# Output tail: the second half of token tile 0 finished on the Vector engine, plus two spacer tensors around the weight ring

A Trainium2 kernel in raw Bass, reviewed for correctness before it was run.

## The reference

~~~python
import math
import jax, jax.numpy as jnp
from jax import lax
import numpy as np
D_MODEL = 1024
BATCH = 1
SEQ = 256
DEPTH = 1
HEAD_DIM = 64
FOX_HEADS = 8
MOBA_HEADS = 8
FOX_WIDTH = FOX_HEADS * HEAD_DIM
MOBA_WIDTH = MOBA_HEADS * HEAD_DIM
MIX_WIDTH = FOX_WIDTH + MOBA_WIDTH
IN_WIDTH = 4 * FOX_WIDTH + FOX_HEADS + 4 * MOBA_WIDTH
FOX_Q_BLOCK = 128
MOBA_BLOCK = 256
MOBA_TOPK = 3
MOBA_Q_CHUNK = 16
RMS_EPS = 1e-6
kernel_name = "hybrid_fox_moba_block"
def rms_norm(x, g):
    xf = x.astype(jnp.float32)
    y = xf * lax.rsqrt(jnp.mean(xf * xf, axis=-1, keepdims=True) + RMS_EPS)
    return (y * g.astype(jnp.float32)).astype(x.dtype)
def alibi_slopes(n_heads):
    return jnp.asarray(2.0 ** (-8.0 * np.arange(1, n_heads + 1) / n_heads), dtype=jnp.float32)
def split_heads(t, n_heads):
    b, s, _ = t.shape
    return t.reshape(b, s, n_heads, HEAD_DIM).transpose(0, 2, 1, 3)
def merge_heads(t):
    b, h, s, d = t.shape
    return t.transpose(0, 2, 1, 3).reshape(b, s, h * d)
def fox_attention(q, k, v, log_f):
    S = q.shape[2]
    F = jnp.cumsum(log_f, axis=-1)
    scale = HEAD_DIM ** -0.5
    outs = []
    for start in range(0, S, FOX_Q_BLOCK):
        end = start + FOX_Q_BLOCK
        qb = q[:, :, start:end]
        kb = k[:, :, :end]
        vb = v[:, :, :end]
        logits = jnp.einsum('bhtd,bhsd->bhts', qb, kb, preferred_element_type=jnp.float32) * scale
        logits = logits + F[:, :, start:end, None] - F[:, :, None, :end]
        t_pos = jnp.arange(start, end)[:, None]
        s_pos = jnp.arange(end)[None, :]
        logits = jnp.where(s_pos <= t_pos, logits, -jnp.inf)
        p = jax.nn.softmax(logits, axis=-1)
        outs.append(jnp.einsum('bhts,bhsd->bhtd', p.astype(v.dtype), vb))
    return jnp.concatenate(outs, axis=2)
def moba_attention(q, k, v, slopes):
    B, H, S, d = q.shape
    nb = -(-S // MOBA_BLOCK)
    pad = nb * MOBA_BLOCK - S
    kp = jnp.pad(k, ((0, 0), (0, 0), (0, pad), (0, 0)))
    vp = jnp.pad(v, ((0, 0), (0, 0), (0, pad), (0, 0)))
    kblk = kp.reshape(B, H, nb, MOBA_BLOCK, d)
    vblk = vp.reshape(B, H, nb, MOBA_BLOCK, d)
    kmean = jnp.mean(kblk.astype(jnp.float32), axis=3)
    n_sel = min(MOBA_TOPK, nb - 1)
    scale = HEAD_DIM ** -0.5
    n_chunks = S // MOBA_Q_CHUNK
    b_idx = jnp.arange(B)[:, None, None, None]
    h_idx = jnp.arange(H)[None, :, None, None]
    blk_ids = jnp.arange(nb)
    in_blk = jnp.arange(MOBA_BLOCK)
    def chunk_fn(c):
        start = c * MOBA_Q_CHUNK
        qc = lax.dynamic_slice_in_dim(q, start, MOBA_Q_CHUNK, axis=2)
        t_pos = start + jnp.arange(MOBA_Q_CHUNK)
        qblk = start // MOBA_BLOCK
        own_start = qblk * MOBA_BLOCK
        k_own = lax.dynamic_slice_in_dim(kp, own_start, MOBA_BLOCK, axis=2)
        v_own = lax.dynamic_slice_in_dim(vp, own_start, MOBA_BLOCK, axis=2)
        s_own = own_start + in_blk
        dist_own = (t_pos[:, None] - s_own[None, :]).astype(jnp.float32)
        lg_own = jnp.einsum('bhqd,bhkd->bhqk', qc, k_own, preferred_element_type=jnp.float32) * scale
        lg_own = lg_own - slopes[:, None, None] * dist_own
        lg_own = jnp.where(s_own[None, :] <= t_pos[:, None], lg_own, -jnp.inf)
        if n_sel == 0:
            p_own = jax.nn.softmax(lg_own, axis=-1)
            return jnp.einsum('bhqk,bhkd->bhqd', p_own.astype(v.dtype), v_own)
        gate = jnp.einsum('bhqd,bhnd->bhqn', qc.astype(jnp.float32), kmean)
        gate = jnp.where(blk_ids < qblk, gate, -jnp.inf)
        _, sel = lax.top_k(gate, n_sel)
        sel_valid = sel < qblk
        k_sel = kblk[b_idx, h_idx, sel]
        v_sel = vblk[b_idx, h_idx, sel]
        s_sel = sel[..., None] * MOBA_BLOCK + in_blk
        dist_sel = (t_pos[None, None, :, None, None] - s_sel).astype(jnp.float32)
        lg_sel = jnp.einsum('bhqd,bhqnkd->bhqnk', qc, k_sel, preferred_element_type=jnp.float32) * scale
        lg_sel = lg_sel - slopes[None, :, None, None, None] * dist_sel
        lg_sel = jnp.where(sel_valid[..., None], lg_sel, -jnp.inf)
        lg_sel = lg_sel.reshape(B, H, MOBA_Q_CHUNK, n_sel * MOBA_BLOCK)
        p = jax.nn.softmax(jnp.concatenate([lg_sel, lg_own], axis=-1), axis=-1).astype(v.dtype)
        p_sel = p[..., :n_sel * MOBA_BLOCK].reshape(B, H, MOBA_Q_CHUNK, n_sel, MOBA_BLOCK)
        p_own = p[..., n_sel * MOBA_BLOCK:]
        return (jnp.einsum('bhqnk,bhqnkd->bhqd', p_sel, v_sel)
                + jnp.einsum('bhqk,bhkd->bhqd', p_own, v_own))
    outs = lax.map(chunk_fn, jnp.arange(n_chunks))
    return outs.transpose(1, 2, 0, 3, 4).reshape(B, H, S, d)
def setup_inputs(seed: int = 0) -> dict:
    key = jax.random.key(seed)
    kx, k1, k2, k3, k4, k5 = jax.random.split(key, 6)
    x = jax.random.normal(kx, (BATCH, SEQ, D_MODEL), jnp.float32)
    norm_pre_g = 1.0 + 0.02 * jax.random.normal(k1, (DEPTH, D_MODEL), jnp.float32)
    w_in = jax.random.normal(k2, (DEPTH, D_MODEL, IN_WIDTH), jnp.float32) * D_MODEL ** -0.5
    fox_forget_b = jax.random.uniform(k3, (DEPTH, FOX_HEADS), jnp.float32, minval=1.0, maxval=5.0)
    w_out = jax.random.normal(k4, (DEPTH, MIX_WIDTH, D_MODEL), jnp.float32) * MIX_WIDTH ** -0.5
    norm_post_g = 1.0 + 0.02 * jax.random.normal(k5, (DEPTH, D_MODEL), jnp.float32)
    return {"x": x, "norm_pre_g": norm_pre_g, "w_in": w_in, "fox_forget_b": fox_forget_b,
            "w_out": w_out, "norm_post_g": norm_post_g}
def reference(x, norm_pre_g, w_in, fox_forget_b, w_out, norm_post_g):
    sizes = [FOX_WIDTH] * 4 + [FOX_HEADS] + [MOBA_WIDTH] * 4
    offsets = [int(o) for o in np.cumsum(sizes)[:-1]]
    slopes = alibi_slopes(MOBA_HEADS)
    for layer in range(DEPTH):
        h = rms_norm(x, norm_pre_g[layer])
        proj = jnp.einsum('bsd,de->bse', h, w_in[layer])
        q_a, k_a, v_a, g_a, f_a, q_b, k_b, v_b, g_b = jnp.split(proj, offsets, axis=-1)
        log_f = jax.nn.log_sigmoid((f_a + fox_forget_b[layer]).astype(jnp.float32))
        y_a = fox_attention(split_heads(q_a, FOX_HEADS), split_heads(k_a, FOX_HEADS),
                            split_heads(v_a, FOX_HEADS), log_f.transpose(0, 2, 1))
        y_a = merge_heads(y_a) * jax.nn.silu(g_a)
        y_b = moba_attention(split_heads(q_b, MOBA_HEADS), split_heads(k_b, MOBA_HEADS),
                             split_heads(v_b, MOBA_HEADS), slopes)
        y_b = merge_heads(y_b) * jax.nn.silu(g_b)
        y = jnp.einsum('bse,ed->bsd', jnp.concatenate([y_a, y_b], axis=-1), w_out[layer])
        x = x + rms_norm(y, norm_post_g[layer])
    return x
_drawn_inputs = setup_inputs
def setup_inputs(seed=0):
    import zlib
    import numpy as np
    out = dict(_drawn_inputs(seed))
    spreads = {}
    factors = {}
    for name, (base, spread) in spreads.items():
        noise = np.random.default_rng([zlib.crc32(name.encode()), seed]).standard_normal(out[name].shape)
        drawn = base * np.exp(spread * noise) if base else spread * noise
        out[name] = __import__('jax').numpy.asarray(drawn.astype(out[name].dtype))
    for name, factor in factors.items():
        out[name] = (out[name] * factor).astype(out[name].dtype)
    return out
~~~

## The kernel before

This version passed the check below.

Parts that the change does not touch are left out, as marked.

~~~python
from contextlib import ExitStack
import concourse.bass as bass
from concourse import mybir
F32 = mybir.dt.float32
F32R = mybir.dt.float32r
ALU = mybir.AluOpType
ACT = mybir.ActivationFunctionType
P = 128
SEQ = 256
D_MODEL = 1024
HEAD_DIM = 64
HEADS = 8
KT = D_MODEL // P
TT = SEQ // P
PAIRS = 2 * HEADS // 2
FOX_PAIRS = HEADS // 2
QUADS = PAIRS // 2
HALF = D_MODEL // 2
UNIT = 1024
V_UNITS = KT
V_WIDTH = D_MODEL + HEADS
V_PITCH = 1056
V_GROUPS = ((0, HALF), (HALF, HALF + SEQ), (HALF + SEQ, V_WIDTH))
PIECES = (((0, SEQ), (SEQ, HALF), (HALF, HALF + SEQ), (HALF + SEQ, V_WIDTH)), ((0, HALF), (HALF, V_WIDTH)),
          ((0, HALF), (HALF, V_WIDTH)))
PIECED = len(PIECES)
PIECES_BEFORE = (0, 3, 4)
G_UNITS, QK_UNITS = PAIRS, 2 * PAIRS
UNITS = V_UNITS + G_UNITS + QK_UNITS
QK_0 = V_UNITS + G_UNITS
RING = 4
OUT_OWN = 4
OUT_BEHIND = (V_UNITS + 3, V_UNITS + 5, V_UNITS + 11, V_UNITS + 13)
EPS = 1e-6
SCALE = HEAD_DIM ** -0.5
MASKED = -1e32
PARTS = ("hi", "lo")
X_LOADS = ((0, 1), (1, 2), (2, 3), (3, 4), (4, 6), (6, 8))
WARM_UP = 8
N_CONST = 3
PASSES = ((0, 0), (0, 1), (1, 0))
V_PASSES = ((0, 0), (1, 0), (0, 1))
NB = P + SEQ
def hybrid_layer(nc, xt, x, g_pre, w_units, w_f, f_bias, w_out, g_post, out):
    ctx = ExitStack()
    def sb(name, shape, dt=F32):
        return ctx.enter_context(nc.sbuf_tensor(name, shape, dt))
    def sem(name):
        return ctx.enter_context(nc.semaphore(name))
    def slope(n):
        return 2.0 ** (-8.0 * (n + 1) / HEADS)
    with ctx:
        x_t = sb("x_t", [P, KT, SEQ])
        xg = [sb(f"xg_{n}", [P, KT, SEQ], F32R) for n in PARTS]
        h32 = sb("h32", [P, KT, SEQ])
        h = [sb(f"h_{n}", [P, KT, SEQ], F32R) for n in PARTS]
        squares = sb("squares", [P, KT, SEQ])
        gpre_col = sb("gpre_col", [P, KT])
        gpost_row = sb("gpost_row", [P, D_MODEL])
        wf = sb("wf", [P, KT, HEADS])
        row_ssq = sb("row_ssq", [P, HEADS])
        raw = sb("raw", [P, RING, V_PITCH])
        w = [sb(f"w_{n}", [P, RING, V_PITCH], F32R) for n in PARTS]
        wo = [sb(f"wo_{n}", [P, OUT_OWN, D_MODEL], F32R) for n in PARTS]
        v = sb("v", [P, TT, 2 * HEADS, 2, HEAD_DIM], F32R)
        q = [sb(f"q_{n}", [P, 4, SEQ], F32R) for n in PARTS]
        k = [sb(f"k_{n}", [P, 2, SEQ], F32R) for n in PARTS]
        bias = sb("bias", [P, 4, P])
        probs = sb("probs", [P, 4, NB])
        p_t0 = [sb(f"p_t0_{n}", [P, 4, SEQ], F32R) for n in PARTS]
        p_t1 = [sb(f"p_t1_{n}", [P, 4, P], F32R) for n in PARTS]
        gate = sb("gate", [P, PAIRS, SEQ])
        y_parts = sb("y_parts", [P, 4, SEQ])
        ident = sb("ident", [P, P])
        ones = sb("ones", [P, P])
        causal = sb("causal", [P, P])
        dist = sb("dist", [P, SEQ])
        q_scale = sb("q_scale", [P, PAIRS - FOX_PAIRS])
        rrow = sb("rrow", [P, SEQ])
        ms = sb("ms", [P, TT])
        root = sb("root", [P, TT])
        rstd = sb("rstd", [P, TT])
        newton = sb("newton", [P, 2, TT])
        neg_max = sb("neg_max", [P, 8])
        row_sum = sb("row_sum", [P, 8])
        row_inv = sb("row_inv", [P, 8])
        out_sq = sb("out_sq", [P, 5])
        out_ms = sb("out_ms", [P, 3])
        out_half = sb("out_half", [P, TT])
        eps_col = sb("eps_col", [P, 1])
        fb_row = sb("fb_row", [P, HEADS])
        forget = sb("forget", [P, 4, TT, HEADS])
        y = xg
        diag = bias[:, 0:TT, :]
        y32, y_cross = y_parts[:, 0:2, :], y_parts[:, 2:4, :]
        raw_out = [y_parts[:, :, :].rearrange("p a n -> p (a n)"), gpost_row[:, :]]
        decay = squares
        x_nat = x_t[:, :, :].rearrange("p a b -> p (a b)").rearrange("p (t d) -> p t d", t=TT)
        decay_row = probs[0:HEADS, 0, 0:SEQ]
        ones_row = probs[0:HEADS, 1, 0:SEQ]
        junk = squares[:, :, :].rearrange("p a b -> p (a b)").rearrange("p (t d) -> p t d", t=TT)
        x_rows = h32[:, :, :].rearrange("p a b -> p (a b)").rearrange("p (t d) -> p t d", t=TT)
        y_post = x_rows
        decay_dram = nc.dram_tensor("decay_rows_scratch", (HEADS, SEQ), F32, kind="Internal").ap()
        unit_banks = [ctx.enter_context(nc.psum_tensor(f"bank{b}", [P, HALF], F32)) for b in range(2)]
        s_banks = ctx.enter_context(nc.psum_tensor("score_banks", [P, 4, HALF], F32))
        t_banks = ctx.enter_context(nc.psum_tensor("value_banks", [P, 2, HALF], F32))
# ... lines 108 to 114 left out
        pt1_ps = [bank[b][:, :].rearrange("p (a n) -> p a n", a=4) for b in (1, 0, 0, 3)]
        out_groups = [(0, slice(0, HALF), bank[1][:, :]), (0, slice(HALF, D_MODEL), bank[2][:, :]),
                      (1, slice(0, HALF), bank[0][:, :]), (1, slice(HALF, HALF + SEQ), bank[4][:, 0:SEQ]),
                      (1, slice(HALF + SEQ, D_MODEL), bank[5][:, 0:SEQ])]
        head_rows = [slice(0, HEAD_DIM), slice(HEAD_DIM, P)]
        s_g_in, s_fb_in = sem("g_pre_in"), sem("f_bias_in")
        s_x_in = [sem(f"x_in{c}") for c in range(len(X_LOADS))]
        s_gpost_in, s_xnat_in = sem("gpost_in"), sem("x_nat_in")
        s_raw_in = [sem(f"raw_in{s}") for s in range(RING)]
        s_piece_in = [sem(f"first_piece_{c}_in") for c in range(3)]
        s_wf_in, s_wf = sem("w_f_in"), sem("forget_columns")
        s_raw_out_in = [sem(f"raw_out_in{s}") for s in range(2)]
        s_hi, s_lo = sem("unit_hi"), sem("unit_lo")
        s_piece_hi, s_piece_lo = sem("unit_piece_hi"), sem("unit_piece_lo")
        s_used = sem("unit_used")
        s_ohi, s_olo = sem("out_unit_hi"), sem("out_unit_lo")
        s_pool, s_dve = sem("pool_chain"), sem("dve_chain")
        s_ones, s_const = sem("ones"), sem("constants")
        s_xghi, s_xglo = sem("xg_hi"), sem("xg_lo")
        s_xrows_in, s_ssq = [sem(f"x_rows_in{t}") for t in range(TT)], sem("row_squares")
        s_ms, s_log, s_inv_root, s_rstd = sem("mean_square"), sem("log_ready"), sem("inverse_root"), sem("rstd_ready")
        s_diag, s_rbc, s_rrow = sem("diag_ready"), sem("rstd_broadcast"), sem("rrow_ready")
        s_fabs, s_fexp, s_fln = sem("f_abs"), sem("f_exp"), sem("f_ln")
        s_flog, s_ftr = sem("log_forget"), sem("log_forget_transposed")
        s_decay, s_decay_st, s_decay_in = sem("decay_rows"), sem("decay_stored"), sem("decay_in")
        s_h32, s_hhi, s_hlo = sem("h32_ready"), sem("h_hi"), sem("h_lo")
        s_vhi, s_vlo = sem("v_hi"), sem("v_lo")
        s_gmul, s_gate = sem("gate_products"), sem("gates_ready")
        s_qhi, s_qlo = sem("q_hi"), sem("q_lo")
        s_khi, s_klo = sem("k_hi"), sem("k_lo")
        s_qk = sem("scores_ready")
        s_bias = sem("bias_ready")
        s_logits = sem("logits_ready")
        s_exp = sem("exp_done")
        s_inv, s_norm = sem("row_inv_ready"), sem("probs_normed")
        s_pt = sem("probs_transposed")
        s_pthi, s_ptlo = sem("pt_hi"), sem("pt_lo")
        s_pv = sem("pv_ready")
        s_ycross, s_ysum = sem("y_cross_ready"), sem("y_sum_ready")
        s_y, s_yhi, s_ylo = sem("y_ready"), sem("y_hi"), sem("y_lo")
        s_ylo_last = sem("last_y_lo")
        s_group = sem("out_group")
        s_osq, s_oms, s_olog = sem("out_squares"), sem("out_mean_square"), sem("out_log")
        s_ohalf, s_oinv = sem("out_minus_half"), sem("out_inverse_root")
        s_ypost, s_yscaled = sem("y_post_ready"), sem("y_post_scaled")
        s_fin = [[sem(f"fin_ready{t}{c}") for c in range(2)] for t in range(TT)]
        s_yscaled_last, s_last = sem("last_columns_scaled"), sem("fin_last_columns")
        s_stored = sem("stored")
        block = ctx.enter_context(nc.Block())
        @block.sync
        def _(sp):
            def load_x(c):
                lo, hi = X_LOADS[c]
                sp.dma_start(x_t[:, lo:hi, :], xt[:, lo:hi, :]).then_inc(s_x_in[c], 16)
            def load_values(u, lo, hi, landed):
                part = slice(u % 2 * HALF + lo % HALF, u % 2 * HALF + (hi - 1) % HALF + 1)
                units = slice(lo // HALF * (V_UNITS // 2) + u // 2, V_UNITS, V_UNITS // 2)
                n = 1 if hi <= HALF else 2 - lo // HALF
                sp.dma_start(raw[:, u % RING, lo:hi].rearrange("p (a c) -> p a c", a=n),
                             w_units[units, :, part][0:n].rearrange("a p c -> p a c")).then_inc(landed, 16)
            load_x(0)
            load_values(0, 0, SEQ, s_piece_in[0])
            load_values(0, SEQ, HALF, s_piece_in[1])
            load_values(0, HALF, D_MODEL, s_raw_in[0])
            load_x(1)
            load_values(1, 0, HALF, s_piece_in[2])
            load_values(1, HALF, D_MODEL, s_raw_in[1])
            for u in range(2, RING):
                load_x(u)
                load_values(u, 0, D_MODEL, s_raw_in[u])
            def load_unit(r, s):
                sp.wait_ge(s_lo, r * RING + s + 1 - RING)
                sp.dma_start(raw[:, s, 0:UNIT], w_units[r * RING + s]).then_inc(s_raw_in[s], 16)
            def load_out_unit(j):
                if j > 1:
                    sp.wait_ge(s_olo, j - 1)
                sp.dma_start(raw_out[j % 2], w_out[j]).then_inc(s_raw_out_in[j % 2], 16)
            for u in range(RING, V_UNITS):
                if u < len(X_LOADS):
                    load_x(u)
                else:
                    t = u - len(X_LOADS)
# ... lines 197 to 213 left out
            sp.wait_ge(s_h32, KT)
            sp.dma_start(x_nat, x).then_inc(s_xnat_in, 16)
            for t, c in ((0, 0), (0, 1), (1, 0)):
                sp.wait_ge(s_fin[t][c], 1)
                sp.dma_start(out[t, :, c * HALF:(c + 1) * HALF],
                             x_nat[:, t, c * HALF:(c + 1) * HALF]).then_inc(s_stored, 16)
            sp.wait_ge(s_last, 1)
            sp.dma_start(out[1, :, HALF + SEQ:], x_nat[:, 1, HALF + SEQ:]).then_inc(s_stored, 16)
            sp.wait_ge(s_stored, 16 * (2 * TT + 1))
        @block.gpsimd
        def _(pool):
# ... lines 225 to 260 left out
            def fox_bias(i):
                heads, mask = slice(2 * i, 2 * i + 2), causal[:, :].unsqueeze(1).to_broadcast((P, 2, P))
                own = slice(2 * (i % 2), 2 * (i % 2) + 2)
                pool.tensor_tensor(bias[:, own, :], decay[:, heads, 0:P], mask, ALU.add).then_inc(s_bias, 1)
                pool.tensor_tensor(decay[:, heads, P:SEQ], decay[:, heads, P:SEQ], mask, ALU.add).then_inc(s_bias, 1)
            def norm_probs(i):
                pool.wait_ge(s_inv, i + 1)
                b = i % 2
                for t, (lo, hi) in enumerate(((0, P), (P, NB))):
                    own = probs[:, 2 * b:2 * b + 2, lo:hi]
                    pool.tensor_tensor(own, own, row_inv[:, 4 * b + t:4 * b + 4:2].unsqueeze(2).to_broadcast((P, 2, hi - lo)),
                                       ALU.mult).then_inc(s_norm, 1)
            def y_low(d):
                pool.wait_ge(s_yhi, d + 1)
                pool.tensor_tensor(y[1][:, 2 * d:2 * d + 2, :], y32[:, :, :], y[0][:, 2 * d:2 * d + 2, :].bitcast(F32),
                                   ALU.subtract).then_inc(s_ylo, 1)
            pool.wait_ge(s_decay_in, 16)
            fox_bias(0)
            fox_bias(1)
            norm_probs(0)
            pool.wait_ge(s_logits, 4)
            fox_bias(2)
            norm_probs(1)
            pool.wait_ge(s_logits, 8)
            fox_bias(3)
            norm_probs(2)
            norm_probs(3)
            y_low(0)
            norm_probs(4)
            norm_probs(5)
            y_low(1)
            norm_probs(6)
            norm_probs(7)
            y_low(2)
            pool.wait_ge(s_yhi, QUADS)
            pool.tensor_tensor(y[1][:, PAIRS - 2, :], y32[:, 0, :], y[0][:, PAIRS - 2, :].bitcast(F32),
                               ALU.subtract).then_inc(s_ylo, 1)
            pool.wait_ge(s_xnat_in, 16)
            pool.wait_ge(s_yscaled, 1)
            pool.tensor_tensor(x_nat[:, 0, HALF:], x_nat[:, 0, HALF:], y_post[:, 0, HALF:], ALU.add).then_inc(s_fin[0][1], 1)
            pool.wait_ge(s_yscaled_last, 1)
            pool.tensor_tensor(x_nat[:, 1, HALF + SEQ:], x_nat[:, 1, HALF + SEQ:], y_post[:, 1, HALF + SEQ:],
                               ALU.add).then_inc(s_last, 1)
        @block.scalar
        def _(act):
            def unit_high(s, n, used=None, width=UNIT):
                act.wait_ge(s_raw_in[s], n)
                if width == V_WIDTH:
                    act.wait_ge(s_wf, (n // 16 - 1) * RING + s + 1)
                if used is not None:
                    act.wait_ge(s_used, used)
                nc.scalar.activation(w[0][:, s, 0:width], raw[:, s, 0:width], ACT.Copy).then_inc(s_hi, 1)
            def out_unit_high(j):
                act.wait_ge(s_raw_out_in[j % 2], 16 * (j // 2 + 1))
                nc.scalar.activation(wo[0][:, j, :], raw_out[j % 2], ACT.Copy).then_inc(s_ohi, 1)
            act.dma_start(gpre_col[:, :], g_pre).then_inc(s_g_in, 16)
            act.preload_act_table_set("natural_log_exp_and_others")
            act.dma_start(wf[:, :, :], w_f).then_inc(s_wf_in, 16)
            act.wait_ge(s_g_in, 16)
            def row_squares(t):
                nc.scalar.activation(junk[:, t, :], x_rows[:, t, :], ACT.Square,
                                     accum_out=row_ssq[:, t:t + 1]).then_inc(s_ssq, 1)
            def x_high(j):
                nc.scalar.activation(xg[0][:, j, :], x_t[:, j, :], ACT.Copy,
                                     scale=gpre_col[:, j:j + 1]).then_inc(s_xghi, 1)
            for c, (lo, hi) in enumerate(X_LOADS):
                act.wait_ge(s_x_in[c], 16)
                for j in range(lo, hi):
                    x_high(j)
                if c < PIECED:
                    for lo, hi in PIECES[c]:
                        last = hi == V_WIDTH
                        act.wait_ge(s_raw_in[c] if lo >= HALF or c == 2 else s_piece_in[2 * c + lo // SEQ], 16)
                        if last:
                            act.wait_ge(s_wf, c + 1)
                        nc.scalar.activation(w[0][:, c, lo:hi], raw[:, c, lo:hi],
                                             ACT.Copy).then_inc(s_hi if last else s_piece_hi, 1)
                elif c < RING:
                    unit_high(c, 16, width=V_WIDTH)
# ... lines 340 to 348 left out
            act.wait_ge(s_log, 1)
            nc.scalar.activation(newton[:, 0, :], root[:, :], ACT.Exp, scale=-0.5).then_inc(s_inv_root, 1)
            unit_high(3, 32, 4, V_WIDTH)
            unit_high(0, 48, 5)
            unit_high(1, 48, 6)
            def value_high(t, c):
                lo, hi = V_GROUPS[c][0], min(V_GROUPS[c][1], D_MODEL)
                nc.scalar.activation(v[:, t, lo // HEAD_DIM:hi // HEAD_DIM, 0, :],
                                     v_banks[t][c][:, 0:hi - lo].rearrange("p (n d) -> p n d", d=HEAD_DIM),
                                     ACT.Copy, scale=rstd[:, t:t + 1]).then_inc(s_vhi, 1)
            act.wait_ge(s_used, V_UNITS)
            act.wait_ge(s_rstd, 1)
            value_high(0, 0)
            value_high(0, 1)
# ... lines 363 to 369 left out
            act.wait_ge(s_fabs, 1)
            nc.scalar.activation(forget[:, 1, :, :], forget[:, 1, :, :], ACT.Exp, scale=-1.0).then_inc(s_fexp, 1)
            act.wait_ge(s_fexp, 1)
            nc.scalar.activation(forget[:, 2, :, :], forget[:, 1, :, :], ACT.Ln, bias=1.0).then_inc(s_fln, 1)
            for n in range(2):
                unit_high(n, 64, V_UNITS + 1 + n)
                part = slice(n * KT // 2, (n + 1) * KT // 2)
                act.wait_ge(s_h32, (n + 1) * KT // 2)
                nc.scalar.activation(h[0][:, part, :], h32[:, part, :], ACT.Copy).then_inc(s_hhi, 1)
            out_unit_high(1)
            unit_high(2, 64, V_UNITS + 3)
# ... lines 381 to 387 left out
            def probs_high(d):
                for n in range(2):
                    act.wait_ge(s_pt, 2 * d + 1 + n)
                    nc.scalar.activation(p_t0[0][:, 2 * n:2 * n + 2, :], t_ps[:, n, :, :], ACT.Copy).then_inc(s_pthi, 1)
                nc.scalar.activation(p_t1[0][:, :, :], pt1_ps[d], ACT.Copy).then_inc(s_pthi, 1)
            def exps(i):
                for a in range(2):
                    act.wait_ge(s_logits, 4 * i + 2 * a + 2)
                    for t, (lo, hi) in enumerate(((0, P), (P, NB))):
                        own, c = probs[:, 2 * (i % 2) + a, lo:hi], 4 * (i % 2) + 2 * a + t
                        nc.scalar.activation(own, own, ACT.Exp, bias=neg_max[:, c:c + 1], scale=-1.0,
                                             accum_out=row_sum[:, c:c + 1]).then_inc(s_exp, 1)
            def cross_rows(d):
                act.wait_ge(s_pv, 2 * d + 2)
                for a, own in enumerate(head_rows):
                    nc.scalar.activation(y_cross[own, :, :], t_ps[head_rows[1 - a], :, a, :], ACT.Copy).then_inc(s_ycross, 1)
            def y_high(d):
                act.wait_ge(s_y, d + 1)
                nc.scalar.activation(y[0][:, 2 * d:2 * d + 2, :], y32[:, :, :], ACT.Copy).then_inc(s_yhi, 1)
            def last_cross_rows(n):
                act.wait_ge(s_pv, PAIRS - 1 + n)
                for a, own in enumerate(head_rows):
                    nc.scalar.activation(y_cross[own, n, :], t_ps[head_rows[1 - a], n, a, :], ACT.Copy).then_inc(s_ycross, 1)
            def last_y_high(n):
                act.wait_ge(s_y, QUADS + n)
                nc.scalar.activation(y[0][:, PAIRS - 2 + n, :], y32[:, n, :], ACT.Copy).then_inc(s_yhi, 1)
            def query_high(i):
                act.wait_ge(s_used, QK_0 + 1 + 2 * i)
                scale = 1.0 if i < FOX_PAIRS else q_scale[:, i - FOX_PAIRS:i - FOX_PAIRS + 1]
                nc.scalar.activation(q[0][:, i % 4, :], bank[q_bank[i]][:, 0:SEQ], ACT.Copy, scale=scale).then_inc(s_qhi, 1)
            def key_high(i):
                act.wait_ge(s_used, QK_0 + 2 + 2 * i)
                nc.scalar.activation(k[0][:, i % 2, :], bank[k_bank[i]][:, 0:SEQ], ACT.Copy).then_inc(s_khi, 1)
            def gates_silu():
                act.wait_ge(s_gmul, PAIRS)
# ... lines 423 to 461 left out
                exps(2 * d + 1)
                next_high(key_unit(2 * d + 4))
                query_high(2 * d + 3)
                cross_rows(d - 1)
                next_high(query_unit(2 * d + 5))
                key_high(2 * d + 3)
                y_high(d - 1)
                next_high(key_unit(2 * d + 5))
            probs_high(QUADS - 2)
            exps(PAIRS - 2)
            exps(PAIRS - 1)
            cross_rows(QUADS - 2)
            y_high(QUADS - 2)
            probs_high(QUADS - 1)
            for n in range(2):
                last_cross_rows(n)
            for n in range(2):
                last_y_high(n)
            act.wait_ge(s_const, N_CONST)
            def inverse_root(t, n, partial):
                act.wait_ge(s_osq, n + 1)
                nc.scalar.activation(root[:, t:t + 1], out_sq[:, n:n + 1], ACT.Ln, bias=partial,
                                     scale=1.0 / D_MODEL).then_inc(s_olog, 1)
                act.wait_ge(s_olog, t + 1)
                nc.scalar.activation(newton[:, 0, t:t + 1], root[:, t:t + 1], ACT.Exp, scale=-0.5).then_inc(s_oinv, 1)
            def partial_mean(n, src, bias):
                act.wait_ge(s_osq, src + 1)
                nc.scalar.activation(out_ms[:, n:n + 1], out_sq[:, src:src + 1], ACT.Identity, bias=bias,
                                     scale=1.0 / D_MODEL).then_inc(s_oms, 1)
                act.wait_ge(s_oms, n + 1)
            for n, (t, cols, group) in enumerate(out_groups):
                act.wait_ge(s_group, n + 1)
                nc.scalar.activation(junk[:, t, cols], group, ACT.Square, accum_out=out_sq[:, n:n + 1]).then_inc(s_osq, 1)
                if n == 0:
                    partial_mean(0, 0, eps_col[:, 0:1])
                elif n == 1:
                    inverse_root(0, 1, out_ms[:, 0:1])
                    act.wait_ge(s_ypost, 2)
                    act.wait_ge(s_rstd, 2)
                    nc.scalar.activation(y_post[:, 0, HALF:], y_post[:, 0, HALF:], ACT.Copy,
                                         scale=rstd[:, 0:1]).then_inc(s_yscaled, 1)
                elif n == 2:
                    partial_mean(1, 2, eps_col[:, 0:1])
                elif n == 3:
                    partial_mean(2, 3, out_ms[:, 1:2])
                    nc.scalar.activation(out_half[:, 1:2], out_ms[:, 2:3], ACT.Copy, scale=-0.5).then_inc(s_ohalf, 1)
            inverse_root(1, 4, out_ms[:, 2:3])
            act.wait_ge(s_ypost, len(out_groups))
            act.wait_ge(s_rstd, TT + 1)
            nc.scalar.activation(y_post[:, 1, HALF + SEQ:], y_post[:, 1, HALF + SEQ:], ACT.Copy,
                                 scale=rstd[:, 1:2]).then_inc(s_yscaled_last, 1)
            act.wait_ge(s_fin[1][1], 1)
            act.dma_start(out[1, :, HALF:HALF + SEQ], x_nat[:, 1, HALF:HALF + SEQ]).then_inc(s_stored, 16)
        @block.vector
        def _(dve):
            done = [0]
            def link(ins):
                done[0] += 1
                ins.then_inc(s_dve, 1)
                dve.wait_ge(s_dve, done[0])
            def unit_low(s, count, width=UNIT):
                dve.wait_ge(s_hi, count)
                nc.vector.tensor_tensor(w[1][:, s, 0:width], raw[:, s, 0:width], w[0][:, s, 0:width].bitcast(F32),
                                        ALU.subtract).then_inc(s_lo, 1)
            dve.wait_ge(s_g_in, 16)
            def x_low(j):
                dve.wait_ge(s_xghi, j + 1)
                nc.vector.scalar_tensor_tensor(out=xg[1][:, j, :], in0=x_t[:, j, :],
                                               scalar=gpre_col[:, j:j + 1], in1=xg[0][:, j, :].bitcast(F32),
                                               op0=ALU.mult, op1=ALU.subtract).then_inc(s_xglo, 1)
            for c, (lo, hi) in enumerate(X_LOADS):
                for j in range(lo, hi):
                    x_low(j)
                if c < PIECED:
                    for g, (lo, hi) in enumerate(PIECES[c]):
                        last = hi == V_WIDTH
                        dve.wait_ge(s_hi if last else s_piece_hi, c + 1 if last else PIECES_BEFORE[c] + g + 1)
                        nc.vector.tensor_tensor(w[1][:, c, lo:hi], raw[:, c, lo:hi], w[0][:, c, lo:hi].bitcast(F32),
# ... lines 540 to 543 left out
            dve.wait_ge(s_ssq, TT)
            nc.vector.tensor_scalar(ms[:, :], row_ssq[:, 0:TT], 1.0 / D_MODEL, EPS, ALU.mult, ALU.add).then_inc(s_ms, 1)
            dve.wait_ge(s_inv_root, 1)
            inv, step = newton[:, 0, :], newton[:, 1, :]
            link(nc.vector.tensor_tensor(step, inv, inv, ALU.mult))
            link(nc.vector.tensor_tensor(step, step, ms[:, :], ALU.mult))
            link(nc.vector.tensor_scalar(step, step, -0.5, 1.5, ALU.mult, ALU.add))
            nc.vector.tensor_tensor(rstd[:, :], inv, step, ALU.mult).then_inc(s_rstd, 1)
            dve.wait_ge(s_rstd, 1)
            dve.wait_ge(s_const, N_CONST)
            for t in range(TT):
                nc.vector.tensor_scalar(diag[:, t, :], ident[:, :], rstd[:, t:t + 1], None, ALU.mult).then_inc(s_diag, 1)
            unit_low(3, 8, V_WIDTH)
            unit_low(0, 9)
# ... lines 558 to 569 left out
            def value_low(n, t, c):
# ... lines 571 to 573 left out
                nc.vector.scalar_tensor_tensor(out=v[:, t, heads, 1, :],
                                               in0=v_banks[t][c][:, 0:hi - lo].rearrange("p (n d) -> p n d", d=HEAD_DIM),
                                               scalar=rstd[:, t:t + 1], in1=v[:, t, heads, 0, :].bitcast(F32),
                                               op0=ALU.mult, op1=ALU.subtract).then_inc(s_vlo, 1)
            def gate_product(u):
# ... lines 579 to 596 left out
            for t in range(TT):
                last = nc.vector.scalar_tensor_tensor(out=z[:, t, :], in0=v_banks[t][2][:, SEQ:SEQ + HEADS],
                                                      scalar=rstd[:, t:t + 1], in1=fb_row[:, :],
                                                      op0=ALU.mult, op1=ALU.add)
            link(last)
            link(nc.vector.tensor_scalar(size, z, -1.0, None, ALU.mult))
# ... lines 603 to 618 left out
            nc.vector.tensor_tensor_scan(decay_row, ones_row, f_ps[0:HEADS, 0:SEQ], 0.0,
                                         ALU.mult, ALU.add).then_inc(s_decay, 1)
            out_unit_low(0)
            unit_low(2, 15)
# ... lines 623 to 638 left out
            def row_logits(i):
# ... lines 640 to 642 left out
                for a in range(2):
                    n = 2 * (i % 2) + a
                    if i < FOX_PAIRS:
                        biases, scale = (bias[:, n, :], decay[:, 2 * i + a, :]), SCALE
                    else:
                        biases, scale = (dist[:, P:SEQ], dist[:, :]), slope(2 * (i - FOX_PAIRS) + a)
                    for t, (lo, hi) in enumerate(((0, P), (P, NB))):
                        c = 2 * n + t
                        nc.vector.tensor_tensor_reduce(out=probs[:, n, lo:hi], in0=s_ps[:, n, lo:hi], in1=biases[t],
                                                       scale=-scale, scalar=3.0e38, op0=ALU.add, op1=ALU.min,
                                                       accum_out=neg_max[:, c:c + 1]).then_inc(s_logits, 1)
            def row_inverses(i):
# ... lines 655 to 671 left out
            def gated(d):
# ... lines 673 to 675 left out
                for a, own in enumerate(head_rows):
                    nc.vector.tensor_tensor(y32[own, :, :], t_ps[own, :, a, :], y_cross[own, :, :],
                                            ALU.add).then_inc(s_ysum, 1)
                dve.wait_ge(s_ysum, 2 * d + 2)
                nc.vector.tensor_tensor(y32[:, :, :], y32[:, :, :], gate[:, 2 * d:2 * d + 2, :], ALU.mult).then_inc(s_y, 1)
            def last_gated(n):
                dve.wait_ge(s_ycross, PAIRS + 2 * n)
                dve.wait_ge(s_ylo, QUADS - 1)
                for a, own in enumerate(head_rows):
                    nc.vector.tensor_tensor(y32[own, n, :], t_ps[own, n, a, :], y_cross[own, n, :],
                                            ALU.add).then_inc(s_ysum, 1)
                dve.wait_ge(s_ysum, PAIRS + 2 * n)
                nc.vector.tensor_tensor(y32[:, n, :], y32[:, n, :], gate[:, PAIRS - 2 + n, :], ALU.mult).then_inc(s_y, 1)
# ... lines 689 to 745 left out
            for n in range(3):
                probs_low(QUADS - 1, n)
            for n in range(2):
                last_gated(n)
            dve.wait_ge(s_yhi, QUADS + 1)
            nc.vector.tensor_tensor(y[1][:, PAIRS - 1, :], y32[:, 1, :], y[0][:, PAIRS - 1, :].bitcast(F32),
                                    ALU.subtract).then_inc(s_ylo_last, 1)
            dve.wait_ge(s_gpost_in, 16)
            dve.wait_ge(s_xnat_in, 16)
            def times_g(n):
                t, cols, group = out_groups[n]
                dve.wait_ge(s_osq, n + 1)
                kept = group if n == 3 else y_post[:, t, cols]
                nc.vector.tensor_tensor(kept, group, gpost_row[:, cols], ALU.mult).then_inc(s_ypost, 1)
            def residual(t, c, groups):
                dve.wait_ge(s_ypost, groups)
                cols = out_groups[groups - 1][1]
                kept = out_groups[3][2] if groups == 4 else y_post[:, t, cols]
                nc.vector.scalar_tensor_tensor(out=x_nat[:, t, cols], in0=kept, scalar=rstd[:, t:t + 1],
                                               in1=x_nat[:, t, cols], op0=ALU.mult, op1=ALU.add).then_inc(s_fin[t][c], 1)
            def out_rstd(t, last):
                r, half = newton[:, 0, t:t + 1], newton[:, 1, t:t + 1]
                dve.wait_ge(s_osq, last + 1)
                dve.wait_ge(s_ohalf, t + 1)
                link(nc.vector.scalar_tensor_tensor(out=half, in0=out_sq[:, last:last + 1], scalar=-0.5 / D_MODEL,
                                                    in1=out_half[:, t:t + 1], op0=ALU.mult, op1=ALU.add))
                times_g(last)
                dve.wait_ge(s_oinv, t + 1)
                link(nc.vector.scalar_tensor_tensor(out=half, in0=r, scalar=half, in1=r, op0=ALU.mult, op1=ALU.mult))
                nc.vector.scalar_tensor_tensor(out=rstd[:, t:t + 1], in0=half, scalar=1.5, in1=r, op0=ALU.add,
                                               op1=ALU.mult).then_inc(s_rstd, 1)
                dve.wait_ge(s_rstd, t + 2)
            times_g(0)
            nc.vector.tensor_scalar(out_half[:, 0:1], out_sq[:, 0:1], -0.5 / D_MODEL, -0.5 * EPS, ALU.mult,
                                    ALU.add).then_inc(s_ohalf, 1)
            out_rstd(0, 1)
            residual(0, 0, 1)
            times_g(2)
            times_g(3)
            out_rstd(1, 4)
            residual(1, 0, 3)
            residual(1, 1, 4)
        @block.tensor
        def _(pe):
            def products(dst, stationary, moving, count, halfway=None):
                n = 0
                for j in range(count):
                    if halfway and j == count // 2:
                        halfway()
                    for a, b in PASSES:
                        n += 1
                        last = nc.tensor.matmul(dst, stationary(a, j), moving(b, j), start=n == 1,
                                                stop=n == count * len(PASSES))
                return last
            def value_part(u, n, lo, hi):
                a, b = V_PASSES[n]
                c = (lo >= HALF) + (lo >= HALF + SEQ)
                first = V_GROUPS[c][0]
                for t in range(TT):
                    last = nc.tensor.matmul(v_banks[t][c][:, lo - first:hi - first], xg[a][:, u, t * P:(t + 1) * P],
                                            w[b][:, u % RING, lo:hi],
                                            start=u == 0 and n == 0 and lo == first,
                                            stop=u == KT - 1 and n == len(PASSES) - 1)
                return last
            def pieced_unit(u):
                pe.wait_ge(s_xghi, u + 1)
                for g, (lo, hi) in enumerate(PIECES[u]):
                    last = hi == V_WIDTH
                    done = u + 1 if last else PIECES_BEFORE[u] + g + 1
                    parts = [(max(lo, a), min(hi, b)) for a, b in V_GROUPS if a < hi and b > lo]
                    pe.wait_ge(s_hi if last else s_piece_hi, done)
                    for a, b in parts:
                        value_part(u, 0, a, b)
                    if g == 0:
                        pe.wait_ge(s_xglo, u + 1)
# ... lines 821 to 1003 left out
def kernel(**inputs):
# ... lines 1005 to 1036 left out
    aps = {n: nc.dram_tensor("in_" + n, a.shape, mybir.dt.from_np(a.dtype), kind="ExternalInput").ap()
           for n, a in arrays.items()}
    aps["out"] = nc.dram_tensor("out_0", (TT, P, D_MODEL), F32, kind="ExternalOutput").ap()
# ... lines 1040 to 1043 left out
~~~

## The change

The finish of the first token tile's upper 512 columns used to travel from ScalarE (scale by `rstd`) to GpSimd (add the residual). It becomes one fused `scalar_tensor_tensor` on VectorE through the existing `residual` helper, which drops two cross-engine hops and the `s_yscaled` semaphore. ScalarE can then go straight on to the squares of the second tile. Two 32-column spacer tensors shift the addresses of the `w` ring and of the tensors after it.

~~~diff
--- before.py
+++ after.py
@@ -19,8 +19,9 @@
 UNIT = 1024
 V_UNITS = KT
 V_WIDTH = D_MODEL + HEADS
 V_PITCH = 1056
+RING_SHIFT = 32
 V_GROUPS = ((0, HALF), (HALF, HALF + SEQ), (HALF + SEQ, V_WIDTH))
 PIECES = (((0, SEQ), (SEQ, HALF), (HALF, HALF + SEQ), (HALF + SEQ, V_WIDTH)), ((0, HALF), (HALF, V_WIDTH)),
           ((0, HALF), (HALF, V_WIDTH)))
 PIECED = len(PIECES)
@@ -59,9 +60,11 @@
         gpost_row = sb("gpost_row", [P, D_MODEL])
         wf = sb("wf", [P, KT, HEADS])
         row_ssq = sb("row_ssq", [P, HEADS])
         raw = sb("raw", [P, RING, V_PITCH])
+        sb("ring_shift", [P, RING_SHIFT])
         w = [sb(f"w_{n}", [P, RING, V_PITCH], F32R) for n in PARTS]
+        sb("ring_shift_back", [P, RING_SHIFT])
         wo = [sb(f"wo_{n}", [P, OUT_OWN, D_MODEL], F32R) for n in PARTS]
         v = sb("v", [P, TT, 2 * HEADS, 2, HEAD_DIM], F32R)
         q = [sb(f"q_{n}", [P, 4, SEQ], F32R) for n in PARTS]
         k = [sb(f"k_{n}", [P, 2, SEQ], F32R) for n in PARTS]
@@ -155,9 +158,9 @@
         s_ylo_last = sem("last_y_lo")
         s_group = sem("out_group")
         s_osq, s_oms, s_olog = sem("out_squares"), sem("out_mean_square"), sem("out_log")
         s_ohalf, s_oinv = sem("out_minus_half"), sem("out_inverse_root")
-        s_ypost, s_yscaled = sem("y_post_ready"), sem("y_post_scaled")
+        s_ypost = sem("y_post_ready")
         s_fin = [[sem(f"fin_ready{t}{c}") for c in range(2)] for t in range(TT)]
         s_yscaled_last, s_last = sem("last_columns_scaled"), sem("fin_last_columns")
         s_stored = sem("stored")
         block = ctx.enter_context(nc.Block())
@@ -295,10 +298,8 @@
             pool.wait_ge(s_yhi, QUADS)
             pool.tensor_tensor(y[1][:, PAIRS - 2, :], y32[:, 0, :], y[0][:, PAIRS - 2, :].bitcast(F32),
                                ALU.subtract).then_inc(s_ylo, 1)
             pool.wait_ge(s_xnat_in, 16)
-            pool.wait_ge(s_yscaled, 1)
-            pool.tensor_tensor(x_nat[:, 0, HALF:], x_nat[:, 0, HALF:], y_post[:, 0, HALF:], ALU.add).then_inc(s_fin[0][1], 1)
             pool.wait_ge(s_yscaled_last, 1)
             pool.tensor_tensor(x_nat[:, 1, HALF + SEQ:], x_nat[:, 1, HALF + SEQ:], y_post[:, 1, HALF + SEQ:],
                                ALU.add).then_inc(s_last, 1)
         @block.scalar
@@ -495,12 +496,8 @@
                 if n == 0:
                     partial_mean(0, 0, eps_col[:, 0:1])
                 elif n == 1:
                     inverse_root(0, 1, out_ms[:, 0:1])
-                    act.wait_ge(s_ypost, 2)
-                    act.wait_ge(s_rstd, 2)
-                    nc.scalar.activation(y_post[:, 0, HALF:], y_post[:, 0, HALF:], ACT.Copy,
-                                         scale=rstd[:, 0:1]).then_inc(s_yscaled, 1)
                 elif n == 2:
                     partial_mean(1, 2, eps_col[:, 0:1])
                 elif n == 3:
                     partial_mean(2, 3, out_ms[:, 1:2])
@@ -779,8 +776,9 @@
             nc.vector.tensor_scalar(out_half[:, 0:1], out_sq[:, 0:1], -0.5 / D_MODEL, -0.5 * EPS, ALU.mult,
                                     ALU.add).then_inc(s_ohalf, 1)
             out_rstd(0, 1)
             residual(0, 0, 1)
+            residual(0, 1, 2)
             times_g(2)
             times_g(3)
             out_rstd(1, 4)
             residual(1, 0, 3)
~~~

## The check

The check is the build for the chip, then a run in the instruction-level simulator with its race detector on. The run must end, and the outputs must be finite and agree with the reference within bounds. The ways it can end:

A. it passes
B. a data race: two accesses to the same memory (SBUF, PSUM or DRAM) that nothing orders, a PSUM bank conflict among them
C. a semaphore race: a wait that different increments can meet, or an increment or clear that is not ordered with a wait and can change what the wait sees
D. deadlock or hang: instructions wait on each other for ever, whether the build finds the cycle, the simulator stops, or the run times out
E. NaN or inf turns up in an output or on the way
F. wrong values: finite, but they differ from the reference by more than the check allows
G. a read of memory that was never written or still holds another tile's data, or an access out of bounds
H. the build refuses the kernel: no space, an operand or instruction that the hardware rules do not allow, or a check of the builder such as low-precision accumulation
I. the chip stops the program with an error

## The review, before the run

**Space.** The listed SBUF tensors sum to about 210.7 KB per partition, and 32-byte rounding of the small ones adds under 200 bytes. The two spacers add 256 bytes, giving about 211.2 KB against about 212,800 bytes usable. They fit. Nothing reads them, so their unwritten contents do not matter.

**New `residual(0, 1, 2)`.**
- It waits `s_ypost >= 2`. `times_g(0)` and the `times_g(1)` inside `out_rstd(0, 1)` give exactly two increments, all from VectorE.
- `cols` is `out_groups[1][1]`, columns 512 to 1023, and `kept` is `y_post[:, 0, cols]`. The indices are right.
- `rstd[:, 0:1]` is covered by `dve.wait_ge(s_rstd, t + 2)` at the end of `out_rstd`.
- `x_nat` is covered by `dve.wait_ge(s_xnat_in, 16)`.
- It increments `s_fin[0][1]` once, which SP awaits before its store. GpSimd no longer touches those columns.
- All operands start at partition 0, and the arithmetic is equivalent to before.

**Stores.** SP issues four and ACT issues one, so `s_stored` reaches 80 as awaited. The remaining GpSimd add still waits on `s_yscaled_last`. No cycle appears, because the change only removes cross-engine waits.

**What the deleted waits also ordered.** ScalarE lost `act.wait_ge(s_ypost, 2)` and `act.wait_ge(s_rstd, 2)` at `n == 1`. Those waits held back everything ScalarE does for groups 2 to 4 until VectorE had finished `out_rstd(0, 1)`.

The memory that ScalarE writes afterwards is disjoint from what VectorE is using:
- `junk` regions are separate per group.
- `out_ms` columns 1 and 2, and column 1 of `root`, `newton` and `out_half`, do not meet VectorE's column 0.
- The output groups sit in different PSUM banks.

**Semaphores after that point.** `s_osq`, `s_olog`, `s_oms` and `s_oinv` are raised only by ScalarE. `s_ypost` and `s_rstd` are raised only by VectorE.

`s_ohalf` is different, because it has two producers:
- VectorE: the `tensor_scalar` on `out_half[:, 0:1]`, `.then_inc(s_ohalf, 1)`.
- ScalarE at `n == 3`: the Copy into `out_half[:, 1:2]`, `.then_inc(s_ohalf, 1)`.

In `out_rstd(0, 1)` the line `dve.wait_ge(s_ohalf, t + 1)` waits for 1 and means VectorE's own increment. Previously ScalarE could not reach `n == 3` before `s_rstd >= 2`. VectorE raises `s_rstd` to 2 only after passing that wait, so the count of 1 had one possible source.

Now ScalarE's path from `n == 1` to `n == 3` waits only on `s_group`, `s_osq`, `s_olog` and `s_oms`. The last three are its own. `s_group` comes from TensorE, whose five groups use distinct banks and have no visible reason to wait for VectorE's tail work. Nothing orders ScalarE's increment after VectorE's wait.

If VectorE lags, ScalarE's increment can satisfy the wait for 1 while the write of `out_half[:, 0:1]` is still in flight. The following `scalar_tensor_tensor` would then read that column. The Vector engine page of the Trainium skill says that program order does not make such a same-engine read safe.

In the likely timing VectorE is well ahead, so the values would come out right. A race detector judges by ordering, though, not by luck. The code splits other multi-producer counts, such as `s_ylo` and `s_ylo_last`; `s_ohalf` was left shared because the removed wait protected it.

**Least trusted place:** `s_ohalf`, with one wait for 1 and two unordered producers. A separate semaphore for the ScalarE increment would repair it. The remaining doubt is whether TensorE's elided lines impose an order, or whether the detector accepts the observed one.

Chances: A 14%, B 6%, C 75%, D 1%, E 0.5%, F 1%, G 0.5%, H 1.5%, I 0.5%.

Forecast: C

## The result

The version failed with a semaphore race.

~~~text
SemaphoreRace: Activation (I-569) increments semaphore 183:out_minus_half from 1 to 2 and is not ordered after DVE (I-917)'s wait for it >= 1, which can be met by DVE (I-914) (incremented it to 1) and also by this update: on hardware the wait may pass after either.
~~~

## The repair

A later version passed the same check. Against the failing version:

~~~diff
--- before.py
+++ after.py
@@ -152,19 +152,19 @@
         s_inv, s_norm = sem("row_inv_ready"), sem("probs_normed")
         s_pt = sem("probs_transposed")
         s_pthi, s_ptlo = sem("pt_hi"), sem("pt_lo")
         s_pv = sem("pv_ready")
         s_ycross, s_ysum = sem("y_cross_ready"), sem("y_sum_ready")
         s_y, s_yhi, s_ylo = sem("y_ready"), sem("y_hi"), sem("y_lo")
         s_ylo_last = sem("last_y_lo")
         s_group = sem("out_group")
         s_osq, s_oms, s_olog = sem("out_squares"), sem("out_mean_square"), sem("out_log")
-        s_ohalf, s_oinv = sem("out_minus_half"), sem("out_inverse_root")
+        s_ohalf, s_oinv = [sem(f"out_minus_half{t}") for t in range(TT)], sem("out_inverse_root")
         s_ypost = sem("y_post_ready")
         s_fin = [[sem(f"fin_ready{t}{c}") for c in range(2)] for t in range(TT)]
         s_yscaled_last, s_last = sem("last_columns_scaled"), sem("fin_last_columns")
         s_stored = sem("stored")
         block = ctx.enter_context(nc.Block())
         @block.sync
         def _(sp):
             def load_x(c):
                 lo, hi = X_LOADS[c]
@@ -495,19 +495,19 @@
                 nc.scalar.activation(junk[:, t, cols], group, ACT.Square, accum_out=out_sq[:, n:n + 1]).then_inc(s_osq, 1)
                 if n == 0:
                     partial_mean(0, 0, eps_col[:, 0:1])
                 elif n == 1:
                     inverse_root(0, 1, out_ms[:, 0:1])
                 elif n == 2:
                     partial_mean(1, 2, eps_col[:, 0:1])
                 elif n == 3:
                     partial_mean(2, 3, out_ms[:, 1:2])
-                    nc.scalar.activation(out_half[:, 1:2], out_ms[:, 2:3], ACT.Copy, scale=-0.5).then_inc(s_ohalf, 1)
+                    nc.scalar.activation(out_half[:, 1:2], out_ms[:, 2:3], ACT.Copy, scale=-0.5).then_inc(s_ohalf[1], 1)
             inverse_root(1, 4, out_ms[:, 2:3])
             act.wait_ge(s_ypost, len(out_groups))
             act.wait_ge(s_rstd, TT + 1)
             nc.scalar.activation(y_post[:, 1, HALF + SEQ:], y_post[:, 1, HALF + SEQ:], ACT.Copy,
                                  scale=rstd[:, 1:2]).then_inc(s_yscaled_last, 1)
             act.wait_ge(s_fin[1][1], 1)
             act.dma_start(out[1, :, HALF:HALF + SEQ], x_nat[:, 1, HALF:HALF + SEQ]).then_inc(s_stored, 16)
         @block.vector
         def _(dve):
@@ -757,30 +757,30 @@
             def residual(t, c, groups):
                 dve.wait_ge(s_ypost, groups)
                 cols = out_groups[groups - 1][1]
                 kept = out_groups[3][2] if groups == 4 else y_post[:, t, cols]
                 nc.vector.scalar_tensor_tensor(out=x_nat[:, t, cols], in0=kept, scalar=rstd[:, t:t + 1],
                                                in1=x_nat[:, t, cols], op0=ALU.mult, op1=ALU.add).then_inc(s_fin[t][c], 1)
             def out_rstd(t, last):
                 r, half = newton[:, 0, t:t + 1], newton[:, 1, t:t + 1]
                 dve.wait_ge(s_osq, last + 1)
-                dve.wait_ge(s_ohalf, t + 1)
+                dve.wait_ge(s_ohalf[t], 1)
                 link(nc.vector.scalar_tensor_tensor(out=half, in0=out_sq[:, last:last + 1], scalar=-0.5 / D_MODEL,
                                                     in1=out_half[:, t:t + 1], op0=ALU.mult, op1=ALU.add))
                 times_g(last)
                 dve.wait_ge(s_oinv, t + 1)
                 link(nc.vector.scalar_tensor_tensor(out=half, in0=r, scalar=half, in1=r, op0=ALU.mult, op1=ALU.mult))
                 nc.vector.scalar_tensor_tensor(out=rstd[:, t:t + 1], in0=half, scalar=1.5, in1=r, op0=ALU.add,
                                                op1=ALU.mult).then_inc(s_rstd, 1)
                 dve.wait_ge(s_rstd, t + 2)
             times_g(0)
             nc.vector.tensor_scalar(out_half[:, 0:1], out_sq[:, 0:1], -0.5 / D_MODEL, -0.5 * EPS, ALU.mult,
-                                    ALU.add).then_inc(s_ohalf, 1)
+                                    ALU.add).then_inc(s_ohalf[0], 1)
             out_rstd(0, 1)
             residual(0, 0, 1)
             residual(0, 1, 2)
             times_g(2)
             times_g(3)
             out_rstd(1, 4)
             residual(1, 0, 3)
             residual(1, 1, 4)
         @block.tensor
~~~

## Why

`s_ohalf` counts two increments from two engines. VectorE raises it after writing column 0:

`nc.vector.tensor_scalar(out_half[:, 0:1], ..., ALU.add).then_inc(s_ohalf, 1)`

ScalarE raises it at `n == 3` after writing column 1:

`nc.scalar.activation(out_half[:, 1:2], out_ms[:, 2:3], ACT.Copy, scale=-0.5).then_inc(s_ohalf, 1)`

The reader is `dve.wait_ge(s_ohalf, t + 1)` in `out_rstd`. For `t = 0` it waits for 1 and means VectorE's own increment. A count of 1 does not say which engine raised it.

**What used to order them.** At `n == 1` ScalarE held `act.wait_ge(s_ypost, 2)` and `act.wait_ge(s_rstd, 2)`. VectorE raises `s_ypost` to 2 in `times_g(last)` inside `out_rstd(0, 1)`, after its `s_ohalf` wait. It raises `s_rstd` to 2 later in the same function; the first count came from the input norm. Either wait therefore placed ScalarE's `n == 3` increment after VectorE's wait. The change removed both, together with the scaling they served.

ScalarE's next waits on VectorE in the tail, `s_ypost >= 5` and `s_rstd >= 3`, stand after the loop, so they come too late. Between `n == 1` and `n == 3` it waits on `s_group` and on its own `s_osq`, `s_olog` and `s_oms`.

**How the message arises.** In the run the events came in the intended order. DVE I-914 took the semaphore to 1, and Activation I-569 took it from 1 to 2. The only ScalarE increment of `s_ohalf` is the Copy at `n == 3`, and the only wait for 1 is the one at `t = 0`. The detector found no ordering path from that wait to the increment, so it reports that the wait "may pass after either".

**The repair.** `s_ohalf` becomes a list of two semaphores. VectorE increments `s_ohalf[0]`, ScalarE increments `s_ohalf[1]`, and `out_rstd` waits with `dve.wait_ge(s_ohalf[t], 1)`. Each semaphore now has one producer, one increment and one wait, so ScalarE cannot satisfy the wait for column 0 however early it runs.

This cures the fault. The wait now guards exactly the column that the next `scalar_tensor_tensor` reads as `in1=out_half[:, t:t + 1]`. The old wait for 2 at `t = 1` was unambiguous, because only two increments exist. Its replacement still covers ScalarE's write of column 1.

All changed lines of the repair belong to this split. It leaves the spacers `ring_shift` and `ring_shift_back`, the new `residual(0, 1, 2)` and the shorter GpSimd tail as they were. The later version passes with them, so none of them is the fault.

A ScalarE wait placed before the `n == 3` increment should also restore the order if only a VectorE event after the `s_ohalf` wait can meet it, as with `s_ypost >= 2`. `s_ypost >= 1` would not do, since `times_g(0)` comes before that wait. Such a wait could give up part of the gained overlap (not run).

**Not settled.** The TensorE lines behind `s_group` are left out above; the tool's "not ordered" shows that they supply no sufficient order. No run shown here has ScalarE arriving first, and no wrong value is reported.

## On a chip

It could do harm: if ScalarE's increment came while the `tensor_scalar` on `out_half[:, 0:1]` was still in flight, the wait for 1 would pass and the next VectorE instruction could read a stale column, which would spoil `rstd` for token tile 0. That rests on the code and on the Trainium skill's page "VectorE: DVE Perf Modes", which says that program order does not make a same-engine read after a write safe. How likely that timing is on a chip is not shown, and in the simulator run the intended increment came first.

## The review in hindsight

The review was right in letter and in cause. The deciding step was to ask what the deleted waits had ordered besides the deleted instruction, and then to list the producers of the semaphores that ScalarE and VectorE use after that point: "`s_ohalf` is different, because it has two producers". It then compared the wait value 1 with both increments and found no remaining edge. Its expectation that VectorE would be ahead while the detector still objects matches the message, which reports no values, and its proposed separate semaphore is what the repair does.

One detail can be added. For `s_ohalf` it argued the old order from `s_rstd >= 2`, which was right; `s_ypost >= 2` gave the same order, since `times_g(last)` also follows the `s_ohalf` wait in `out_rstd(0, 1)`. This does not affect the forecast, because the change removed both waits.

## What to carry to other kernels

When a change deletes a wait, list everything that engine does afterwards and check which increments and memory accesses the wait was holding back, not only the instruction it stood in front of. For each semaphore raised by more than one engine, check that a wait for a partial count can be met by one set of increments only. Where another producer's increment could meet the wait and is not ordered after it, give each producer its own semaphore, as the passing version does.
